# A change to a kernel

A Trainium2 kernel in raw Bass. Each change is traced through the code before it is run; then its result is given, and at the end why.

## The inputs

From the reference program:

~~~python
D_MODEL = 2048
BATCH = 1
SEQ = 256
DEPTH = 1
D_RNN = 2048
N_RNN_BLOCKS = 8
RNN_BLOCK = D_RNN // N_RNN_BLOCKS
CONV_WIDTH = 4
LRU_C = 8.0
N_Q_HEADS = 32
N_KV_HEADS = 4
HEAD_DIM = 64
Q_GROUP = N_Q_HEADS // N_KV_HEADS
WINDOW = 128
ATTN_BLOCK = 128
ROPE_THETA = 10000.0
D_FF = 4 * D_MODEL
RMS_EPS = 1e-6
NEG_INF = -1e30
IN_SPLITS = (D_RNN, D_RNN, N_Q_HEADS * HEAD_DIM, N_KV_HEADS * HEAD_DIM, N_KV_HEADS * HEAD_DIM, D_MODEL, D_MODEL)
IN_OFFSETS = tuple(int(o) for o in np.cumsum(IN_SPLITS)[:-1])
D_IN = int(sum(IN_SPLITS))
Q_CHUNK = 128
A_CONFIGS = ((128, 1), (512, 4), (2048, 16))
N_A_GROUPS = len(A_CONFIGS)
A_HEADS_PER_GROUP = 4
A_HEADS = N_A_GROUPS * A_HEADS_PER_GROUP
A_BLOCK = 128
B_HEADS = 8
MOBA_BLOCK = 256
MOBA_TOPK = 3
C_KV_HEADS = 3
C_GROUP = 4
C_HEADS = C_KV_HEADS * C_GROUP
CMP_STRIDE = 16
CMP_LEN = 2 * CMP_STRIDE
CMP_HIDDEN = 128
SLC_BLOCK = 64
SLC_TOPN = 16
WIN = 512
FORCE_SCORE = 1e9
N_HEADS = A_HEADS + B_HEADS + C_HEADS
def setup_inputs(seed=0):
    out = dict(first_inputs(seed))
    for name, value in second_inputs(seed + 1).items():
        if name != "x":
            out[name + "_2"] = value
    return out
def setup_inputs(seed=0):
    import zlib
    import numpy as np
    out = dict(_drawn_inputs(seed))
    spreads = {}
    factors = {'b_rg_a': 8.0,
     'b_rg_x': 8.0,
     'attn_sinks': 3.353,
     'norm_attn_2': 4.933,
     'conv_b_2': 6.184,
     'norm_mlp_2': 5.65}
    for name, (base, spread) in spreads.items():
        noise = np.random.default_rng([zlib.crc32(name.encode()), seed]).standard_normal(out[name].shape)
        drawn = base * np.exp(spread * noise) if base else spread * noise
        out[name] = __import__('jax').numpy.asarray(drawn.astype(out[name].dtype))
    for name, factor in factors.items():
        out[name] = (out[name] * factor).astype(out[name].dtype)
    return out
~~~

## The kernel

This version passes the check below. Parts that the changes do not touch are left out, as marked.

~~~python
from contextlib import ExitStack
import concourse.bass as bass
import numpy as np
from concourse import mybir
F32 = mybir.dt.float32
F32R = mybir.dt.float32r
I32 = mybir.dt.int32
ALU = mybir.AluOpType
ACT = mybir.ActivationFunctionType
AX = mybir.AxisListType
P = 128
S = 256
D = 2048
NC_D = D // P
EPS = 1e-6
HD = 64
QS = HD ** -0.5
NEG = -1e30
SUB = 16
HALF = SUB // 2
# ... lines 21 to 27 left out
SC = 384
JOB_C, JOB_A, JOB_B = 0, 12, 16
N_CMP = S // 16 - 1
CMP_LEN = 32
KV_C = 3
# ... lines 33 to 38 left out
U0, N_UNITS, T0 = {}, 0, {}
_t = 0
for _name, _n, _ in STREAM:
    U0[_name], T0[_name] = N_UNITS, _t
# ... lines 43 to 55 left out
        self.eng, self.sem, self.base, self.i, self.per, self.k = eng, sem, 0, 0, 0, 0
    def begin(self, i, per):
        self.i, self.per, self.k = i, per, 0
# ... lines 59 to 61 left out
    def flush(self):
        self.base, self.k = self.base + self.k, 0
    def mark(self, ins):
        self.k += 1
        ins.then_inc(self.sem, 1)
        return self.base + self.i * self.per + self.k
    def wait(self, value):
        self.eng.wait_ge(self.sem, value)
# ... lines 70 to 73 left out
def windows(t, part, n_part, col, dims):
    a = t[part:part + n_part, col:col + 1]
    return bass.AP(a.tensor, a.offset, [list(a.ap[0])] + [list(d) for d in dims])
def program(nc, dram):
    with ExitStack() as ctx:
        top = [(nc.sbuf_base + 31) // 32 * 32]
        def place(name, shape, dtype=F32, at=None):
            size = int(np.prod(shape[1:])) * 4
            off = top[0] if at is None else at
            if at is None:
                top[0] += (size + 31) // 32 * 32
            return nc.alloc_sbuf_tensor_at(name, shape, dtype, offset=off)
# ... lines 86 to 90 left out
        KB = 1024
        w_raw = place("w_raw", [P, 2, SUB * P])
        w2 = place("w2", [P, 4, 2, HALF * P], F32R)
        w_hi, w_lo = w2[:, :, 0, :], w2[:, :, 1, :]
        x = place("x", [P, NC_D, S])
        h2 = place("h2", [P, NC_D, 2, S], F32R)
        h_hi, h_lo = h2[:, :, 0, :], h2[:, :, 1, :]
        reg_d = region(64 * KB)
        reg_c = region(16 * KB)
# ... lines 100 to 108 left out
        gates = place("gates", [P, 2 * NC_D, S], at=reg_d + 32 * KB)
# ... lines 110 to 132 left out
        vv = place("vv", [P, 2, S], at=reg_e)
# ... lines 134 to 139 left out
        bias_a = place("bias_a", [P, 3, SC], at=reg_e + 9 * KB + 256)
# ... lines 141 to 155 stand in the diff
        bias_b = place("bias_b", [P, 3, SC], at=reg_k)
        par = place("par", [P, N_PARAM])
        const = place("const", [P, N_CONST])
        ones = place("ones", [P, P])
        tmp_all = place("tmp", [P, 6, 264])
        tmp = [tmp_all[:, j, :] for j in range(6)]
# ... lines 162 to 167 left out
        low = place("low", [P, 2, S], at=reg_k + 3 * KB)
        sinks = place("sinks", [P, 32])
# ... lines 170 to 175 stand in the diff
        pos_i = place("pos_i", [P, S], I32, at=reg_c)
        pos = place("pos", [P, S], at=reg_c + KB)
# ... lines 178 to 184 left out
        PS = ctx.enter_context(nc.psum_tensor("PS", [P, 8, 512], F32))
        def sem(name):
            return ctx.enter_context(nc.semaphore(name))
        def pcol(name, c, width=1):
            return par[:, bass.ds(PARAM_COLS[name] + c, width)]
        par_landed = sem("par_landed")
        small_landed = sem("small_landed")
        x_landed = [sem(f"x_landed{k}") for k in range(4)]
        late_landed = sem("late_landed")
        w_landed = [sem(f"w_landed{s}") for s in range(2)]
        hi_ready = sem("hi_ready")
        lo_ready = sem("lo_ready")
        half_done = sem("half_done")
        acc_free = sem("acc_free")
# ... lines 199 to 201 left out
        sq_ready = sem("sq_ready")
# ... lines 203 to 206 left out
        h_hi_ready = sem("h_hi_ready")
        h_ready = sem("h_ready")
        raw_hi = sem("raw_hi")
# ... lines 210 to 218 stand in the diff
        rows_mm = sem("rows_mm")
# ... lines 220 to 231 left out
        rg_evac = sem("rg_evac")
# ... lines 233 to 239 left out
        yr_ready = sem("yr_ready")
# ... lines 241 to 292 left out
        def units_done(u):
            return 4 + 2 * u + 2
        block = ctx.enter_context(nc.Block())
        @block.sync
        def _(sp):
# ... lines 298 to 363 left out
            for g in range(4):
                own = slice(4 * g, 4 * g + 4)
                sp.wait_ge(x_new, 32 + 4 * g + 4)
                sp.dma_start(dram["out"][:, own, :], qy[:, own, :]).then_inc(out_stored, 16)
            sp.wait_ge(out_stored, 64)
# ... lines 369 to 400 stand in the diff
            def add_squares(norm):
                n = NC_D * norm
                pool.wait_ge(sums_ready, norm)
                pool.wait_ge(sq_ready, n + 1)
                pool.tensor_copy(sq_sum[:], tmp[0][:, 0:S]).then_inc(ss_step, 1)
                def add(c, s):
                    pool.wait_ge(sq_ready, n + c + 1)
                    pool.wait_ge(ss_step, 2 + n + c)
                    pool.tensor_tensor(sq_sum[:], sq_sum[:], tmp[s][:, 0:S], ALU.add).then_inc(ss_step, 1)
# ... lines 410 to 502 left out
        def _(pe):
# ... lines 504 to 601 left out
            def pair_v(name, i, first, odd):
# ... lines 603 to 608 left out
                for s in range(2):
                    for hf in range(2):
                        pe.wait_ge(lo_ready, 4 + 2 * (U0[name] + 2 * i + s) + hf + 1)
                        for k in range(HALF // 2):
                            w0, w1 = (w[:, 2 * s + hf, k * S:(k + 1) * S] for w in (w_hi, w_lo))
                            c = HALF * s + HALF // 2 * hf + k
                            for th in range(2):
                                acc = PS[:, 5 * odd + th, 0:S]
# ... lines 617 to 619 left out
                                mm = pe.matmul(acc, a1, w0, start=False, stop=c == NC_D - 1)
                        mm.then_inc(half_done, 1)
            def sum_features(norm):
# ... lines 623 to 628 stand in the diff
                pe.matmul(PS[:, 7, 0:S], ones[:], sq_sum[:], start=True, stop=False)
# ... lines 630 to 633 left out
                pe.wait_ge(sq_ready, NC_D * (norm + 1))
                pe.matmul(PS[:, 7, 0:S], ones[:], tmp[1][:, 0:S], start=False, stop=True).then_inc(sums_ready, 1)
            def add_square(norm, c):
# ... lines 637 to 639 left out
                pe.wait_ge(sq_ready, NC_D * norm + c + 1)
                mm = pe.matmul(PS[:, 7, 0:S], ones[:], tmp[c % 2][:, 0:S], start=c == 0, stop=c == NC_D - 1)
                mm.then_inc(ss_step if c < NC_D - 1 else sums_ready, 1)
            def keep_busy(n, a, b):
                for _ in range(n):
                    pe.matmul(PS[:, 6, :], a, b, start=True, stop=True)
# ... lines 646 to 655 stand in the diff
                    s, hf = hx // 2, hx % 2
                    u = U0["RG"] + 2 * bh + s
                    pe.wait_ge(lo_ready, 4 + 2 * u + hf + 1)
# ... lines 659 to 665 stand in the diff
                                r0, r1 = (r[:, 8 * bh + 4 * hf + 2 * b + kk, :] for r in (d_hi, d_lo))
                                pe.matmul(acc, w0, r0, start=kk == 0, stop=False)
# ... lines 668 to 674 stand in the diff
                pe.wait_ge(rope_done, c + 1)
                pe.matmul(PS[:, 6 + s, 0:S], rot_t, tmp[s][:, 0:S], start=True, stop=True).then_inc(rot_ready, 1)
# ... lines 677 to 683 stand in the diff
            pair_v("V", 0, True, 1)
            def scores1(gp, tile):
# ... lines 686 to 690 left out
                for e in range(2):
                    lo, up = HD * e, HD * e + HD
                    mm = pe.matmul(PS[:, 2 + e, P:SC], q1s[lo:up, P:S], kt[lo:up, gp, :], start=True, stop=True)
                mm.then_inc(s1_ready, 1)
            def turn1(tile):
                pe.wait_ge(p1_ready, tile + 1)
                pe.wait_ge(pt1_ready, 2 + 2 * tile)
                for e in range(2):
                    for b in range(3):
                        mm = pe.transpose(PS[:, 4 + e, b * P:(b + 1) * P], sb1[:, e, b * P:(b + 1) * P], ident)
# ... lines 701 to 744 left out
            for var in range(4):
                mm = pe.matmul(PS[0:32, 2 + var, :], table[:], onehot[:, var, :], start=True, stop=True)
                if var < 3:
# ... lines 748 to 754 stand in the diff
            keep_busy(16, u_hi[:, 0, 0:P], u2[:, 0].rearrange("p a b -> p (a b)"))
# ... lines 756 to 762 stand in the diff
            for j in range(CMP_LEN):
                for br in range(2):
                    lo, up = HD * br, HD * br + HD
                    mm = pe.matmul(PS[:, 2 + br, 0:KV_C * N_CMP], cw1[lo:up, j, :],
                                   kpe[lo:up].rearrange("p v n j -> p (v n) j")[:, :, j],
                                   start=j == 0, stop=j == CMP_LEN - 1)
            mm.then_inc(hid_mm, 1)
# ... lines 770 to 772 left out
            for kv in range(KV_C):
                mm = pe.matmul(PS[0:N_CMP, 7, kv * HD:(kv + 1) * HD], hid[:, 1, kv * N_CMP:(kv + 1) * N_CMP],
# ... lines 775 to 936 left out
            for h in range(NC_D // 2):
                pe.wait_ge(acc_free, T0["OB"] + max(2, 2 * h))
                pe.wait_ge(lo_ready, 4 + 2 * U0["OB"] + h + 1)
                for j in range(2):
                    acc = PS[:, 2 * (h % 2) + j, 0:S]
                    for k in range(SUB_B):
                        sub = SUB_B * j + k
                        w0, w1 = (w[:, h % 4, sub * P:(sub + 1) * P] for w in (w_hi, w_lo))
                        pe.matmul(acc, w0, h_hi[:, 6 + k, :], start=k == 0, stop=False)
                        pe.matmul(acc, w0, h_lo[:, 6 + k, :], start=False, stop=False)
# ... lines 947 to 953 stand in the diff
# ... lines 954 to 959 left out
        def run_pairs(eng, name, trips, body, peel=False, link=None, per=0):
# ... lines 961 to 976 left out
        def _(act):
# ... lines 978 to 983 left out
            def half_hi(pair, s, hf, subs):
                n0, n1 = split_sizes(subs)
                n, off = (n0, 0) if hf == 0 else (n1, n0)
                if hf == 0:
                    act.wait_ge(w_landed[s], 16 * pair + 16)
                act.wait_ge(half_done, 4 * pair + 2 * s + hf + 1)
                act.activation(w_hi[:, 2 * s + hf, 0:n * P], w_raw[:, s, off * P:(off + n) * P], ACT.Copy)\
                    .then_inc(hi_ready, 1)
# ... lines 992 to 995 left out
            def next_hi(pair, s, subs, hf=None):
                at = (pair, 1) if s == 0 else (pair + 1, 0)
                for k in (0, 1) if hf is None else (hf,):
                    if subs:
                        half_hi(*at, k, subs)
# ... lines 1001 to 1030 left out
            def round_h(gain):
                with act.Fori(0, NC_D // 4) as i:
                    for s in range(4):
                        c = 4 * i + s
                        act.wait_ge(hv_ready, n_hv[0] + c + 1)
# ... lines 1036 to 1058 stand in the diff
                act.activation(d_hi[:, c, :], xr[:, c, :], ACT.Copy).then_inc(xr_hi, 1)
            def x_lower(c, s):
                act.wait_ge(half_done, units_done(U0["X"] + c))
                act.wait_ge(xr_ready, c + 1)
                act.activation(tmp[s][:, 3:3 + S], PS[:, s, S:2 * S], ACT.Copy).then_inc(x_low, 1)
            def tap(c, s):
# ... lines 1065 to 1112 stand in the diff
            act.preload_act_table(ACT.Exp)
            act.wait_ge(xr_lo, NC_D)
            def rope_in(c, s):
                act.wait_ge(half_done, units_done(U0["Q"] + c))
                act.wait_ge(rope_done, c + 1)
                act.activation(tmp[s][:, 0:S], PS[:, s, S:2 * S], ACT.Copy).then_inc(low_ready, 1)
            act.wait_ge(rg_evac, 2 + 8)
            with act.Fori(0, 8) as i:
                for s in range(2):
# ... lines 1122 to 1127 left out
                    act.activation(tmp[4 + s][:, 0:S], gates[:, c, :], ACT.Tanh).then_inc(lru_act, 1)
# ... lines 1129 to 1131 left out
            act.activation(gates[:, 0:NC_D, :], gates[:, 0:NC_D, :], ACT.Sqrt).then_inc(lru_mult, 1)
            rope_in(16, 0)
            next_hi(U0["Q"] // 2 + 8, 1, SUB)
# ... lines 1135 to 1142 stand in the diff
                act.activation(d_hi[:, c, :], tmp[4 + s][:, 0:S], ACT.Copy).then_inc(y_hi, 1)
            def body(i, n):
                for s in range(2):
                    c = 2 * i + s
                    first = isinstance(i, int)
# ... lines 1148 to 1167 stand in the diff
                act.wait_ge(o1_ready, 2 + tile)
                for e in range(2):
                    act.activation(pt1[:, e, :], PS[:, 4 + e, 0:SC], ACT.Copy).then_inc(pt1_ready, 1)
# ... lines 1171 to 1194 left out
            def body(i, n):
                for s in range(2):
# ... lines 1197 to 1202 stand in the diff
            def body(i, n):
                for s in range(2):
# ... lines 1205 to 1210 stand in the diff
            run_pairs(act, "MA", 8, body)
            act.preload_act_table(ACT.Sqrt)
# ... lines 1213 to 1251 left out
                def body(i, n):
                    for s in range(2):
                        c, name = 2 * i + s, f"DN{hx}"
                        pair = U0[name] // 2 + 2 * i + s
                        next_hi(pair, 0, n)
                        next_hi(pair, 1, n)
                        if hx:
                            act.wait_ge(acc_free, 2 + T0[name] + c + 1)
                            branch_square(c, s)
                            branch_gain("norm_mlp_post", c)
# ... lines 1262 to 1444 left out
                    def body(i, n):
                        for s in range(2):
                            pair = U0["FD0"] // 2 + 2 * i + s
                            next_hi(pair, 0, DN2_SUB)
                            next_hi(pair, 1, n if s else DN2_SUB)
# ... lines 1450 to 1452 left out
                    def body(i, n):
                        for s in range(2):
                            pair = U0["FD1"] // 2 + 2 * i + s
                            next_hi(pair, 0, DN2_SUB)
                            next_hi(pair, 1, n if s else DN2_SUB)
                            square_x("FD1", 2 * i + s, s)
                            act.activation(qy[:, 2 * i + s, :], x[:, 2 * i + s, :], ACT.Identity,
                                           scale=pcol("norm_final_2", 2 * i + s)).then_inc(out_scaled, 1)
# ... lines 1461 to 1464 left out
        def _(dve):
# ... lines 1466 to 1479 left out
            def half_lo(pair, s, hf, subs):
                n0, n1 = split_sizes(subs)
                n, off = (n0, 0) if hf == 0 else (n1, n0)
                slot = 2 * s + hf
                dve.wait_ge(hi_ready, 4 * pair + 2 * s + hf + 1)
                tt(w_lo[:, slot, 0:n * P], w_raw[:, s, off * P:(off + n) * P],
                   w_hi[:, slot, 0:n * P].bitcast(F32), ALU.subtract).then_inc(lo_ready, 1)
            def next_lo(pair, s, subs, hf=None):
                at = (pair, 1) if s == 0 else (pair + 1, 0)
                for k in (0, 1) if hf is None else (hf,):
                    if subs:
                        half_lo(*at, k, subs)
            def merge(out, s):
                return dve.tensor_reduce(out, PS[:, s, :].rearrange("p (a b) -> p b a", a=2), AX.X, ALU.add)
            n_norm, n_h, n_b = [0], [0], [0]
            rstd = tmp[3][:, 0:S]
# ... lines 1496 to 1503 stand in the diff
                bufs = [4, 0]
                def scaled(p, b):
                    dve.wait_ge(h_ready, n_h[0] + 2 * p + 2)
# ... lines 1507 to 1534 left out
            def add_branch(next_gain=None):
# ... lines 1536 to 1561 left out
                    add(NC_D // 2 - 1)
# ... lines 1563 to 1569 stand in the diff
                tt(w_lo[:, 2 * s + hf, :], w_raw[:, s, hf * HALF * P:(hf + 1) * HALF * P],
# ... lines 1571 to 1645 stand in the diff
            tap2 = link.mark(stt(last_t, tmp[1][:, 2:2 + S], conv_w(15, 2), last_t, ALU.mult, ALU.add))
            conv_lo(NC_D - 2)
            link.wait(tap2)
            link(stt(last_t, tmp[1][:, 1:1 + S], conv_w(15, 1), last_t, ALU.mult, ALU.add))
# ... lines 1650 to 1656 stand in the diff
            link(tt(lam[:, 4, :], lam[:, 2, :], lam[:, 3, :], ALU.mult))
# ... lines 1658 to 1661 left out
            link(stt(lam[:, 6, :], lam[:, 6, :], 1.0, lam[:, 4, :], ALU.add, ALU.mult))
# ... lines 1663 to 1669 stand in the diff
            c3 = float(np.float32(TWO_PI - c1 - c2))
# ... lines 1671 to 1675 left out
            for dst, turn in ((2, 0.0), (3, 0.25)):
# ... lines 1677 to 1680 left out
                link(stt(ang[:, dst, :], ang[:, 1, :], -c2, ang[:, dst, :], ALU.mult, ALU.add))
# ... lines 1682 to 1695 stand in the diff
            def gated_x(c):
                tt(gates[:, NC_D + c, :], gates[:, NC_D + c, :], xr[:, c, :], ALU.mult)
# ... lines 1698 to 1713 stand in the diff
                    next_lo(U0["Q"] // 2 + i, s, SUB)
# ... lines 1715 to 1718 left out
                    if more is False or not isinstance(i, int) or s:
                        dve.wait_ge(acc_free, 2 + T0["Q"] + c)
# ... lines 1721 to 1733 left out
            dve.wait_ge(acc_free, 2 + T0["Q"] + 16)
            rope(15, 1, qy[:, 15, :])
            join_q(16, 0)
# ... lines 1737 to 1743 stand in the diff
            def y_part(c, s):
                dve.wait_ge(y_hi, c + 1)
                tt(d_lo[:, c, :], tmp[4 + s][:, 0:S], d_hi[:, c, :].bitcast(F32), ALU.subtract).then_inc(y_lo, 1)
            def input(c):
                tt(gates[:, NC_D + c, :], gates[:, NC_D + c, :], gates[:, c, :], ALU.mult).then_inc(lru_in, 1)
            def recur(c, s):
# ... lines 1750 to 1758 stand in the diff
            def body(i, more):
                for s in range(2):
                    c, pair = 2 * i + s, U0["Y"] // 2 + i
                    first = more and isinstance(i, int)
                    next_lo(pair, s, SUB, 0)
                    recur(c, s)
# ... lines 1765 to 1772 stand in the diff
                        gate_y(c - 1, 1 - s)
            dve.wait_ge(lru_mult, 1)
            input(0)
            body(0, True)
# ... lines 1777 to 1784 stand in the diff
            next_lo(U0["V"] // 2, 1, SUB, 0)
# ... lines 1786 to 1813 left out
            for gp in range(2):
# ... lines 1815 to 1836 left out
                    body(i)
# ... lines 1838 to 1847 stand in the diff
                    dve.wait_ge(half_done, units_done(U0["MR"] + c))
                    dve.wait_ge(acc_free, T0["MR"] + c + 1)
                    link(merge(tmp[2 + s][:, 0:S], s))
                    tt(gates[:, c, :], tmp[2 + s][:, 0:S], tmp[s][:, 0:S], ALU.mult).then_inc(acc_free, 1)
            run_pairs(dve, "MR", 8, body, link=link, per=2)
            def mix_part(c, s):
                dve.wait_ge(mix_hi, c + 1)
                tt(d_lo[:, c, :], tmp[4 + s][:, 0:S], d_hi[:, c, :].bitcast(F32), ALU.subtract).then_inc(mix_lo, 1)
# ... lines 1856 to 1861 stand in the diff
                    if not isinstance(i, int) or i + s:
# ... lines 1863 to 1868 left out
                    tt(tmp[4 + s][:, 0:S], tmp[2][:, 0:S], gates[:, c, :], ALU.add).then_inc(mix_ready, 1)
            run_pairs(dve, "MA", 8, body, peel=True, link=link, per=2)
            mix_part(NC_D - 1, 1)
            def body(i, n):
                for s in range(2):
                    c = 2 * i + s
                    next_lo(U0["O"] // 2 + i, s, n)
                    dve.wait_ge(half_done, units_done(U0["O"] + c))
                    merge(qy[:, c, :], s).then_inc(acc_free, 1)
# ... lines 1878 to 1927 left out
                def body(i, n):
                    for s in range(2):
                        next_lo(U0[name] // 2 + i, s, n if s else subs_of[name])
# ... lines 1931 to 2110 left out
                def body(i, n):
                    for s in range(2):
                        c = 2 * i + s
                        pair = U0[name] // 2 + 2 * i + s
                        next_lo(pair, 0, subs_of[name])
                        next_lo(pair, 1, n if s else subs_of[name])
                        dve.wait_ge(half_done, units_done(2 * pair + 1))
                        link(tt(x[:, c, :], PS[:, s, S:2 * S], x[:, c, :], ALU.add))
                        tt(x[:, c, :], PS[:, s, 0:S], x[:, c, :], ALU.add).then_inc(acc_free, 1)
# ... lines 2120 to 2170 left out
        first = m % HD < HD // 2
# ... lines 2172 to 2223 left out
    for hx in range(2):
# ... lines 2225 to 2253 left out
    for hx in range(2):
# ... lines 2255 to 2272 left out
~~~

## The check

Each version is built for the chip and then run in the instruction-level simulator with its race detector on. The run must end, and the outputs must be finite and agree with the reference within bounds. A version can fail by a data race, a semaphore race, a deadlock, NaN or inf, wrong values, a read of memory that it has not written, or a refusal by the build. The simulator fills memory that was never written with NaN and refuses most reads of bytes that still belong to an earlier tile.

## Change 1, to the kernel above

~~~diff
--- before.py
+++ after.py
@@ -141,15 +141,14 @@
         sbc = place("sbc", [P, 2, 2, N_CMP], at=reg_e + 14 * KB)
         cmask = place("cmask", [P, 2, 2, N_CMP], at=reg_e + 14 * KB + 256)
         x_sq = place("x_sq", [P, NC_D, S], at=reg_d)
-        r2 = place("r2", [P, NC_D, 2, S], F32R, at=reg_d + 32 * KB)
-        r_hi, r_lo = r2[:, :, 0, :], r2[:, :, 1, :]
-        ht = place("ht", [P, 4, S], at=reg_c + 10 * KB)
         f2 = place("f2", [P, NC_D, 2, S], F32R, at=reg_c)
         f_hi, f_lo = f2[:, :, 0, :], f2[:, :, 1, :]
         reg_k = region(5 * KB)
         kt = place("kt", [P, 2, S], at=reg_k)
         sq_sum = place("sq_sum", [P, S], at=reg_k)
         rstd2 = place("rstd2", [P, S], at=reg_k + 2 * KB)
+        rstd_x = place("rstd_x", [P, S], at=reg_k + KB)
+        rstd_g = place("rstd_g", [P, S], at=reg_k + 3 * KB)
         cos = place("cos", [P, S], at=reg_k + 2 * KB)
         sin = place("sin", [P, S], at=reg_k + 3 * KB)
         is_reset = place("is_reset", [P, S], at=reg_k + 4 * KB)
@@ -170,6 +169,7 @@
         sp8 = place("sp8", [P, NC_D])
         eps = place("eps", [P, 1])
         small = place("small", [P, 64])
+        rstd_tok = place("rstd_tok", [P, 8])
         assert top[0] <= nc.sbuf_usable_end, (top[0], nc.sbuf_usable_end)
         ident = const[:, C_ID:C_ID + P]
         rot_t = const[:, C_ROT:C_ROT + P]
@@ -210,9 +210,12 @@
         raw_lo = sem("raw_lo")
         x_low = sem("x_low")
         x_scaled = sem("x_scaled")
-        rstd_ready = sem("rstd_ready")
-        ht_scaled = sem("ht_scaled")
-        ht_ready = sem("ht_ready")
+        y_low = sem("y_low")
+        y_scaled = sem("y_scaled")
+        gate_scaled = sem("gate_scaled")
+        tok_sums = sem("tok_sums")
+        tok_std = sem("tok_std")
+        tok_ready = sem("tok_ready")
         gain_scaled = sem("gain_scaled")
         branch_scaled = sem("branch_scaled")
         x_new = sem("x_new")
@@ -369,32 +372,10 @@
         @block.gpsimd
         def _(pool):
             pool.sem_inc(ss_step, 2)
-            for k in range(4):
-                own = slice(4 * k, 4 * k + 4)
-                pool.wait_ge(x_landed[k], 16)
-                pool.tensor_tensor(x_sq[:, own, :], x[:, own, :], x[:, own, :], ALU.mult).then_inc(sq_ready, 4)
+            pool.wait_ge(x_landed[3], 16)
             pool.dma_start(const[:], dram["const"]).then_inc(small_landed, 16)
             pool.dma_start(pos_i[:], dram["pos"].partition_broadcast(P)).then_inc(small_landed, 16)
             pool.dma_start(sinks[:], dram["sinks"].partition_broadcast(P)).then_inc(small_landed, 16)
-            def scaled_h(c):
-                pool.wait_ge(h_ready, c + 1)
-                pool.tensor_tensor(ht[:, c % 4, :], x[:, c, :], rstd2[:], ALU.mult).then_inc(ht_scaled, 1)
-            def gain_h(c):
-                pool.wait_ge(ht_scaled, c + 1)
-                pool.tensor_scalar(ht[:, c % 4, :], ht[:, c % 4, :], pcol("norm_mix_pre", c), None, ALU.mult)                    .then_inc(ht_ready, 1)
-            def lower_h(c):
-                pool.wait_ge(h_hi_ready, c + 1)
-                pool.tensor_tensor(h_lo[:, c, :], ht[:, c % 4, :], h_hi[:, c, :].bitcast(F32), ALU.subtract).then_inc(h_ready, 1)
-            pool.wait_ge(rstd_ready, 1)
-            scaled_h(0)
-            scaled_h(1)
-            gain_h(0)
-            for c in range(NC_D):
-                if c + 2 < NC_D:
-                    scaled_h(c + 2)
-                if c + 1 < NC_D:
-                    gain_h(c + 1)
-                lower_h(c)
             def free_last_square(norm):
                 pool.wait_ge(sums_ready, norm + 1)
                 pool.sem_inc(ss_step, 1)
@@ -623,6 +604,9 @@
                 if norm == 0:
                     pe.wait_ge(ss_step, 2 + NC_D)
                     pe.matmul(PS[:, 7, 0:S], ones[:], sq_sum[:], start=True, stop=True).then_inc(sums_ready, 1)
+                    for th in range(2):
+                        mm = pe.matmul(PS[:, 6, th:th + 1], sq_sum[:, th * P:(th + 1) * P], ones[:, 0:1], start=True, stop=True)
+                    mm.then_inc(tok_sums, 1)
                     return
                 pe.wait_ge(ss_step, 2 + NC_D * (norm + 1) - 1)
                 pe.wait_ge(std_ready, norm)
@@ -646,10 +630,9 @@
             def x_sums(i, s):
                 if isinstance(i, int) and s == 0:
                     sum_features(0)
-            pe.wait_ge(hi_ready, 1)
-            keep_busy(4, w_hi[:, 0, 0:P], w_hi[:, 0, 0:2 * S])
-            product("X", 16, r2, ready=(raw_lo, 0), mid=x_sums, joint=2)
-            pe.wait_ge(acc_free, 2 + T0["Q"])
+            pe.wait_ge(raw_lo, 1)
+            keep_busy(12, h_hi[:, 0, 0:P], h2[:, 0].rearrange("p a b -> p (a b)"))
+            product("X", 16, h2, ready=(raw_lo, 0), mid=x_sums, joint=2)
             with pe.Fori(0, 2) as bh:
                 pe.wait_ge(xr_lo, 8 * bh + 8)
                 for hx in range(4):
@@ -659,7 +642,7 @@
                     pe.wait_ge(rg_evac, 4 * bh + hx + 1)
                     for b in range(2):
                         for m in range(2):
-                            acc = PS[:, 2 * hf + b, m * S:(m + 1) * S]
+                            acc = PS[:, 2 + 2 * hf + b, m * S:(m + 1) * S]
                             for kk in range(2):
                                 sub = (b * 2 + m) * 2 + kk
                                 w0, w1 = (w[:, 2 * s + hf, sub * P:(sub + 1) * P] for w in (w_hi, w_lo))
@@ -668,7 +651,6 @@
                                 pe.matmul(acc, w0, r1, start=False, stop=False)
                                 mm = pe.matmul(acc, w1, r0, start=False, stop=kk == 1)
                     mm.then_inc(half_done, 1)
-            pe.wait_ge(rg_evac, 2 + 8)
             pe.wait_ge(small_landed, 48)
             def rotate(c, s):
                 pe.wait_ge(acc_free, 2 + T0["Q"] + c + 1)
@@ -677,7 +659,6 @@
             def rotate_mid(i, s):
                 if not (isinstance(i, int) and s == 0):
                     rotate(2 * i + s - 1, 1 - s)
-            pe.wait_ge(h_ready, 4 + NC_D)
             product("Q", 18, h2, mid=rotate_mid, peel=True)
             rotate(17, 1)
             product("Y", 16, h2)
@@ -748,7 +729,7 @@
                     keep_busy(3, d_hi[:, 0, 0:P], d2[:, 0].rearrange("p a b -> p (a b)"))
             mm.then_inc(rows_mm, 1)
             for hx in range(2):
-                product(f"UP{hx}", 32, h2, ready=None if hx else (h_ready, 4 + NC_D),
+                product(f"UP{hx}", 32, h2, ready=None if hx else (h_ready, 4),
                         norm=None if hx else 2, joint=3 if hx == 0 else 0)
                 product2(f"DN{hx}", 16, u2, (u_ready, 2 + FF1_H * hx))
             sum_features(3)
@@ -756,7 +737,7 @@
             for c in range(NC_D):
                 add_square(4, c)
             keep_busy(12, u_hi[:, 0, 0:P], u2[:, 0].rearrange("p a b -> p (a b)"))
-            product("C2", 12, h2, ready=(h_ready, 4 + 2 * NC_D), joint=3)
+            product("C2", 12, h2, ready=(h_ready, 4 + NC_D), joint=3)
             pair_v("VC", 0, True, 0)
             pe.wait_ge(consts2_landed, 64)
             pe.wait_ge(kpe_ready, KV_C)
@@ -947,7 +928,7 @@
                         mm = pe.matmul(acc, w1, h_hi[:, 6 + k, :], start=False, stop=k == SUB_B - 1)
                 mm.then_inc(half_done, 1)
             for hx in range(2):
-                product(f"FU{hx}", 44, f2, ready=None if hx else (h_ready, 4 + 3 * NC_D),
+                product(f"FU{hx}", 44, f2, ready=None if hx else (h_ready, 4 + 2 * NC_D),
                         norm=None if hx else 5)
                 product2(f"FD{hx}", 16, u2, (u_ready, 2 + 2 * FF1_H + FF2_H * hx), subs=DN2_SUB)
             sum_features(6)
@@ -1036,23 +1017,29 @@
                         act.activation(h_hi[:, c, :], tmp[(4, 5, 0, 1)[s]][:, 0:S], ACT.Identity, scale=pcol(gain, c))\
                             .then_inc(h_hi_ready, 1)
                 n_hv[0] += NC_D
-            def raw_high(c):
-                act.activation(r_hi[:, c, :], x[:, c, :], ACT.Identity, scale=pcol("norm_mix_pre", c)).then_inc(raw_hi, 1)
+            def raw_high(k):
+                act.wait_ge(x_landed[k], 16)
+                for c in range(4 * k, 4 * k + 4):
+                    act.activation(h_hi[:, c, :], x[:, c, :], ACT.Identity, scale=pcol("norm_mix_pre", c)).then_inc(raw_hi, 1)
+            def first_weights_hi(s, hf):
+                act.wait_ge(w_landed[s], 16)
+                act.activation(w_hi[:, 2 * s + hf, :], w_raw[:, s, hf * HALF * P:(hf + 1) * HALF * P], ACT.Copy)\
+                    .then_inc(hi_ready, 1)
+            def x_square(k):
+                own = slice(4 * k, 4 * k + 4)
+                act.activation(x_sq[:, own, :], x[:, own, :], ACT.Square).then_inc(sq_ready, 4)
             act.preload_act_table(ACT.Sqrt)
             act.wait_ge(par_landed, 16)
-            for k in range(2):
-                act.wait_ge(x_landed[k], 16)
-                for c in range(4 * k, 4 * k + 4):
-                    raw_high(c)
-            for hf in range(2):
-                for s in range(2):
-                    act.wait_ge(w_landed[s], 16)
-                    act.activation(w_hi[:, 2 * s + hf, :], w_raw[:, s, hf * HALF * P:(hf + 1) * HALF * P], ACT.Copy)\
-                        .then_inc(hi_ready, 1)
-            for k in range(2, 4):
-                act.wait_ge(x_landed[k], 16)
-                for c in range(4 * k, 4 * k + 4):
-                    raw_high(c)
+            raw_high(0)
+            raw_high(1)
+            first_weights_hi(0, 0)
+            x_square(0)
+            for s, hf in ((1, 0), (0, 1), (1, 1)):
+                first_weights_hi(s, hf)
+            raw_high(2)
+            raw_high(3)
+            for k in range(1, 4):
+                x_square(k)
             n_sq[0] += NC_D
             def conv_hi(c):
                 act.wait_ge(xr_ready, 2 + c + 1)
@@ -1065,48 +1052,45 @@
                 act.wait_ge(x_scaled, c + 1)
                 act.activation(tmp[2 + s][:, 0:S], tmp[s][:, 3:3 + S], ACT.Identity, scale=pcol("conv_w", 4 * c + 3),
                                bias=pcol("conv_b", c)).then_inc(tap_ready, 1)
-            def round_h_x(c, slot):
-                act.wait_ge(ht_ready, c + 1)
-                act.activation(h_hi[:, c, :], ht[:, slot, :], ACT.Copy).then_inc(h_hi_ready, 1)
-            def body(i, first=False, last=False):
+            def body(i):
                 for s in range(2):
                     c, pair = 2 * i + s, U0["X"] // 2 + i
-                    more = not last or s == 0
-                    if not first:
-                        x_lower(c, s)
-                        if more:
-                            half_hi(pair + 1, s, 0, SUB)
+                    x_lower(c, s)
+                    half_hi(pair + 1, s, 0, SUB)
                     tap(c, s)
-                    if more and (not first or s):
-                        half_hi(pair + 1, s, 1, SUB)
-                    if not first or s:
-                        conv_hi(c - 1)
-                    round_h_x(c, 2 * (i % 2) + s)
+                    half_hi(pair + 1, s, 1, SUB)
+                    conv_hi(c - 1)
             half_hi(1, 0, 0, SUB)
             x_lower(0, 0)
             half_hi(1, 0, 1, SUB)
             x_lower(1, 1)
             half_hi(1, 1, 0, SUB)
             deviation()
+            act.wait_ge(tok_sums, 1)
+            act.activation(rstd_tok[:, 0:2], PS[:, 6, 0:2], ACT.Sqrt, bias=eps[:, 0:1], scale=1.0 / D).then_inc(tok_std, 1)
             act.wait_ge(lam_exp_in, 1)
             act.activation(lam[:, 2, :], lam[:, 1, :], ACT.Exp).then_inc(lam_exp, 1)
-            body(0, first=True)
-            for i in range(1, 7):
+            tap(0, 0)
+            half_hi(1, 1, 1, SUB)
+            tap(1, 1)
+            conv_hi(0)
+            for i in range(1, 8):
                 body(i)
-            body(7, last=True)
+            act.preload_act_table(ACT.Sigmoid)
             conv_hi(NC_D - 1)
-            act.preload_act_table(ACT.Sigmoid)
-            with act.Fori(0, 2) as bh:
+            for bh in range(2):
                 for mat in range(2):
                     u, pair = U0["RG"] + 2 * bh + mat, U0["RG"] // 2 + bh
-                    next_hi(pair, mat, SUB)
                     for hf in range(2):
                         act.wait_ge(half_done, 4 + 2 * u + hf + 1)
                         for t in range(4):
                             c = 8 * bh + 4 * hf + t
-                            ins = act.activation(gates[:, 16 * mat + c, :], PS[:, 2 * hf + t // 2, t % 2 * S:(t % 2 + 1) * S],
+                            bank = 2 + 2 * hf + t // 2
+                            ins = act.activation(gates[:, 16 * mat + c, :], PS[:, bank, t % 2 * S:(t % 2 + 1) * S],
                                                  ACT.Sigmoid, bias=pcol("b_rg_x" if mat else "b_rg_a", c))
                         ins.then_inc(rg_evac, 1)
+                        if bh == 0 or mat == 0:
+                            half_hi(pair + 1, mat, hf, SUB)
             act.wait_ge(ang_ready, 1)
             act.activation(sin[:], ang[:, 2, :], ACT.Sin)
             act.activation(cos[:], ang[:, 3, :], ACT.Sin).then_inc(rope_tab, 1)
@@ -1135,8 +1119,12 @@
             act.preload_act_table(ACT.Gelu_apprx_tanh)
             rope_in(17, 1)
             act.wait_ge(rope_done, 2 + 18)
+            def y_lower(c, s):
+                act.wait_ge(half_done, units_done(U0["Y"] + c))
+                act.wait_ge(yr_ready, c + 1)
+                act.activation(tmp[s][:, 0:S], PS[:, s, S:2 * S], ACT.Copy).then_inc(y_low, 1)
             def gelu(c, s):
-                act.wait_ge(acc_free, 2 + T0["Y"] + c + 1)
+                act.wait_ge(y_scaled, c + 1)
                 act.activation(tmp[s][:, 0:S], tmp[s][:, 0:S], ACT.Gelu_apprx_tanh).then_inc(gelu_ready, 1)
             def round_y(c, s):
                 act.wait_ge(yr_ready, 2 + c + 1)
@@ -1148,20 +1136,25 @@
                     next_hi(U0["Y"] // 2 + i, s, n, 0)
                     if not first:
                         round_y(c - 2, s)
+                    if not first or s:
+                        y_lower(c - 1, 1 - s)
                     next_hi(U0["Y"] // 2 + i, s, n, 1)
                     if not first or s:
                         gelu(c - 1, 1 - s)
             run_pairs(act, "Y", 8, body, peel=True)
             next_hi(U0["V"] // 2, 0, SUB, 0)
             round_y(NC_D - 2, 0)
+            y_lower(NC_D - 1, 1)
             gelu(NC_D - 1, 1)
             next_hi(U0["V"] // 2, 0, SUB, 1)
             next_hi(U0["V"] // 2, 1, SUB, 0)
             round_y(NC_D - 1, 1)
             next_hi(U0["V"] // 2, 1, SUB, 1)
+            act.wait_ge(tok_ready, 1)
             act.wait_ge(half_done, units_done(U0["V"] + 1))
             for th in range(2):
-                act.activation(vv[:, th, :], PS[:, 5 + th, 0:S], ACT.Copy).then_inc(acc_free, 1)
+                act.activation(vv[:, th, :], PS[:, 5 + th, 0:S], ACT.Identity, scale=rstd_tok[:, 2 + th:3 + th])\
+                    .then_inc(acc_free, 1)
             act.preload_act_table(ACT.Exp)
             def copy_pt1(tile):
                 act.wait_ge(t1_ready, 2 + tile + 1)
@@ -1197,6 +1190,7 @@
                     c = 2 * i + s
                     next_hi(U0["MR"] // 2 + i, s, n)
                     act.wait_ge(acc_free, T0["MR"] + c + 1)
+                    act.wait_ge(gate_scaled, 2 * i + 2)
                     act.activation(tmp[s][:, 0:S], gates[:, c, :], ACT.Sigmoid).then_inc(sg_ready, 1)
                     act.activation(h_hi[:, c, :], qy[:, c, :], ACT.Copy).then_inc(ya_hi, 1)
             run_pairs(act, "MR", 8, body)
@@ -1205,6 +1199,7 @@
                     c = 2 * i + s
                     next_hi(U0["MA"] // 2 + i, s, n)
                     act.wait_ge(acc_free, T0["MA"] + c + 1)
+                    act.wait_ge(gate_scaled, NC_D + 2 * i + 2)
                     act.activation(tmp[s][:, 0:S], gates[:, NC_D + c, :], ACT.Sigmoid).then_inc(sg_ready, 1)
                     act.wait_ge(mix_ready, c + 1)
                     act.activation(d_hi[:, c, :], tmp[4 + s][:, 0:S], ACT.Copy).then_inc(mix_hi, 1)
@@ -1496,8 +1491,8 @@
             def inverse_deviation(out=rstd):
                 n_norm[0] += 1
                 dve.wait_ge(std_ready, n_norm[0])
-                dve.reciprocal(out, tmp[2][:, 0:S]).then_inc(rstd_ready, 1)
-                dve.wait_ge(rstd_ready, n_norm[0])
+                link(dve.reciprocal(out, tmp[2][:, 0:S]))
+                link.flush()
             rstd_twice = windows(tmp[3], 0, P, 0, [[0, 2], [1, S]])
             def normalise(gain, mid=None):
                 inverse_deviation()
@@ -1563,7 +1558,7 @@
                 n_b[0] += NC_D
             def raw_lower(c):
                 dve.wait_ge(raw_hi, c + 1)
-                stt(r_lo[:, c, :], x[:, c, :], pcol("norm_mix_pre", c), r_hi[:, c, :].bitcast(F32),
+                stt(h_lo[:, c, :], x[:, c, :], pcol("norm_mix_pre", c), h_hi[:, c, :].bitcast(F32),
                     ALU.mult, ALU.subtract).then_inc(raw_lo, 1)
             def first_weights(s, hf):
                 dve.wait_ge(hi_ready, 2 * hf + s + 1)
@@ -1571,75 +1566,66 @@
                    w_hi[:, 2 * s + hf, :].bitcast(F32), ALU.subtract).then_inc(lo_ready, 1)
             for c in range(8):
                 raw_lower(c)
-            first_weights(0, 0)
-            first_weights(1, 0)
+            for hf in range(2):
+                for s in range(2):
+                    first_weights(s, hf)
+            for c in range(8, NC_D):
+                raw_lower(c)
             dve.wait_ge(sq_ready, 8)
-            add_1 = link.mark(tt(x_sq[:, 0:4, :], x_sq[:, 0:4, :], x_sq[:, 4:8, :], ALU.add))
-            first_weights(0, 1)
-            first_weights(1, 1)
-            for c in range(8, 12):
-                raw_lower(c)
-            link.wait(add_1)
+            link(tt(x_sq[:, 0:4, :], x_sq[:, 0:4, :], x_sq[:, 4:8, :], ALU.add))
             dve.wait_ge(sq_ready, 12)
-            add_2 = link.mark(tt(x_sq[:, 0:4, :], x_sq[:, 0:4, :], x_sq[:, 8:12, :], ALU.add))
-            for c in range(12, NC_D):
-                raw_lower(c)
-            link.wait(add_2)
+            link(tt(x_sq[:, 0:4, :], x_sq[:, 0:4, :], x_sq[:, 8:12, :], ALU.add))
             dve.wait_ge(sq_ready, 16)
             link(tt(x_sq[:, 0:4, :], x_sq[:, 0:4, :], x_sq[:, 12:16, :], ALU.add))
             link(tt(x_sq[:, 0:2, :], x_sq[:, 0:2, :], x_sq[:, 2:4, :], ALU.add))
             tt(sq_sum[:], x_sq[:, 0, :], x_sq[:, 1, :], ALU.add).then_inc(ss_step, NC_D)
-            n_h[0] += NC_D
             def conv_lo(c):
                 dve.wait_ge(xr_hi, c + 1)
                 tt(d_lo[:, c, :], xr[:, c, :], d_hi[:, c, :].bitcast(F32), ALU.subtract).then_inc(xr_lo, 1)
-            def join_x_halves(c, s):
+            def join_halves(c, s):
                 dve.wait_ge(x_low, c + 1)
                 pad = tmp[s][:, 3:3 + S]
-                return tt(pad, PS[:, s, 0:S], pad, ALU.add)
+                tt(pad, PS[:, s, 0:S], pad, ALU.add).then_inc(acc_free, 1)
             def scale_x(c, s):
                 pad = tmp[s][:, 3:3 + S]
-                tt(pad, pad, rstd2[:], ALU.mult).then_inc(x_scaled, 1)
+                dve.wait_ge(acc_free, 2 + T0["X"] + c + 1)
+                tt(pad, pad, rstd_x[:], ALU.mult).then_inc(x_scaled, 1)
             def conv_w(c, k):
                 return pcol("conv_w", 4 * c + k)
-            def body(i, last=False):
+            def body(i):
                 for s in range(2):
                     c, pair = 2 * i + s, U0["X"] // 2 + i
                     pad, t2 = tmp[1 - s], tmp[3 - s][:, 0:S]
-                    more = not last or s == 0
-                    join_x_halves(c, s).then_inc(acc_free, 1)
+                    join_halves(c, s)
                     dve.wait_ge(tap_ready, c)
                     tap2 = link.mark(stt(t2, pad[:, 2:2 + S], conv_w(c - 1, 2), t2, ALU.mult, ALU.add))
-                    if more:
-                        half_lo(pair + 1, s, 0, SUB)
-                    dve.wait_ge(acc_free, 2 + T0["X"] + c + 1)
+                    half_lo(pair + 1, s, 0, SUB)
                     scale_x(c, s)
                     link.wait(tap2)
                     tap1 = link.mark(stt(t2, pad[:, 1:1 + S], conv_w(c - 1, 1), t2, ALU.mult, ALU.add))
                     conv_lo(c - 2)
-                    if more:
-                        half_lo(pair + 1, s, 1, SUB)
+                    half_lo(pair + 1, s, 1, SUB)
                     link.wait(tap1)
                     stt(xr[:, c - 1, :], pad[:, 0:S], conv_w(c - 1, 0), t2, ALU.mult, ALU.add).then_inc(xr_ready, 1)
-            join_x_halves(0, 0).then_inc(acc_free, 1)
+            join_halves(0, 0)
             half_lo(1, 0, 0, SUB)
-            join_x_halves(1, 1).then_inc(acc_free, 1)
+            join_halves(1, 1)
             half_lo(1, 0, 1, SUB)
             half_lo(1, 1, 0, SUB)
-            inverse_deviation(rstd2[:])
+            inverse_deviation(rstd_x[:])
             scale_x(0, 0)
             scale_x(1, 1)
             half_lo(1, 1, 1, SUB)
+            dve.wait_ge(tok_std, 1)
+            dve.reciprocal(rstd_tok[:, 2:4], rstd_tok[:, 0:2]).then_inc(tok_ready, 1)
             dve.wait_ge(tap_ready, 1)
             link(stt(tmp[2][:, 0:S], tmp[0][:, 2:2 + S], conv_w(0, 2), tmp[2][:, 0:S], ALU.mult, ALU.add))
             link(stt(tmp[2][:, 0:S], tmp[0][:, 1:1 + S], conv_w(0, 1), tmp[2][:, 0:S], ALU.mult, ALU.add))
             stt(xr[:, 0, :], tmp[0][:, 0:S], conv_w(0, 0), tmp[2][:, 0:S], ALU.mult, ALU.add).then_inc(xr_ready, 1)
             link.flush()
-            with dve.Fori(1, 7) as i:
+            with dve.Fori(1, 8) as i:
                 link.begin(i - 1, 4)
                 body(i)
-            link.begin(6, 4)
-            body(7, last=True)
             link.end(7)
             last_t = tmp[3][:, 0:S]
             dve.wait_ge(tap_ready, NC_D)
@@ -1650,7 +1636,6 @@
             stt(xr[:, 15, :], tmp[1][:, 0:S], conv_w(15, 0), last_t, ALU.mult, ALU.add).then_inc(xr_ready, 1)
             link.flush()
             conv_lo(NC_D - 1)
-            next_lo(U0["RG"] // 2, 0, SUB)
             dve.wait_ge(lam_exp, 1)
             link(ts(lam[:, 3, :], lam[:, 2, :], 2.0, None, ALU.add))
             link(dve.reciprocal(lam[:, 3, :], lam[:, 3, :]))
@@ -1663,7 +1648,7 @@
             link(ts(lam[:, 7, :], lam[:, 0, :], 0.0, 0.5, ALU.max, ALU.mult))
             link(tt(lam[:, 6, :], lam[:, 6, :], lam[:, 7, :], ALU.add))
             link(ts(sp8[:], lam[:, 6, :], 16.0, None, ALU.mult))
-            next_lo(U0["RG"] // 2, 1, SUB)
+            half_lo(U0["RG"] // 2 + 1, 0, 0, SUB)
             TWO_PI = 2 * np.pi
             c1 = 6.28125
             c2 = float(np.float32(np.round((TWO_PI - c1) * 2 ** 21) / 2 ** 21))
@@ -1682,14 +1667,18 @@
                 link(stt(ang[:, dst, :], ang[:, 1, :], -c3, ang[:, dst, :], ALU.mult, ALU.add))
                 if turn:
                     link(ts(ang[:, dst, :], ang[:, dst, :], np.pi / 2, None, ALU.add))
+                else:
+                    half_lo(U0["RG"] // 2 + 1, 0, 1, SUB)
                 ins = ts(ang[:, dst, :], ang[:, dst, :], edge, -edge, ALU.min, ALU.max)
                 if not turn:
                     link(ins)
             ins.then_inc(ang_ready, 1)
+            half_lo(U0["RG"] // 2 + 1, 1, 0, SUB)
             link(ts(is_reset[:], pos[:], 0.0, RESET, ALU.is_equal, ALU.mult))
             link.flush()
-            next_lo(U0["RG"] // 2 + 1, 0, SUB)
-            next_lo(U0["RG"] // 2 + 1, 1, SUB)
+            half_lo(U0["RG"] // 2 + 1, 1, 1, SUB)
+            half_lo(U0["Q"] // 2, 0, 0, SUB)
+            half_lo(U0["Q"] // 2, 0, 1, SUB)
             def log_decay(c):
                 r = gates[:, c, :]
                 stt(r, r, sp8[:, bass.ds(c, 1)], is_reset[:], ALU.mult, ALU.add).then_inc(lru_log, 1)
@@ -1698,16 +1687,21 @@
             def decay(c, s):
                 dve.wait_ge(lru_act, c + 1)
                 stt(gates[:, c, :], a_sq[:, c, :], 1.0, tmp[4 + s][:, 0:S], ALU.add, ALU.mult).then_inc(lru_pre, 1)
-            def rope(c, s, out):
+            def rope(c, s, out, last=False):
                 dve.wait_ge(rope_done, 2 + c)
                 link(tt(tmp[2][:, 0:S], tmp[s][:, 0:S], cos[:], ALU.mult))
                 dve.wait_ge(rot_ready, c + 1)
                 link(tt(tmp[3][:, 0:S], PS[:, 6 + s, 0:S], sin[:], ALU.mult))
+                if last:
+                    link(dve.tensor_copy(rstd_g[:], rstd_x[:]))
                 tt(out, tmp[2][:, 0:S], tmp[3][:, 0:S], ALU.add).then_inc(rope_done, 1)
             def join_q(c, s):
                 dve.wait_ge(low_ready, c + 1)
                 tt(tmp[s][:, 0:S], PS[:, s, 0:S], tmp[s][:, 0:S], ALU.add).then_inc(acc_free, 1)
             dve.wait_ge(rope_tab, 1)
+            tt(cos[:], cos[:], rstd_x[:], ALU.mult)
+            link(tt(sin[:], sin[:], rstd_x[:], ALU.mult))
+            link.flush()
             def body(i, more):
                 for s in range(2):
                     c = 2 * i + s
@@ -1737,7 +1731,7 @@
             next_lo(U0["Q"] // 2 + 8, 1, SUB)
             for t in range(2):
                 dve.wait_ge(acc_free, 2 + T0["Q"] + 17 + t)
-                rope(16 + t, t, kt[:, t, :])
+                rope(16 + t, t, kt[:, t, :], last=t == 1)
                 if t == 0:
                     join_q(17, 1)
             link.flush()
@@ -1750,9 +1744,12 @@
                 dve.wait_ge(yr_ready, c + 1)
                 dve.wait_ge(lru_in, c + 1)
                 dve.tensor_tensor_scan(tmp[2 + s][:, 0:S], a_lru[:, c, :], gates[:, NC_D + c, :], 0.0, ALU.mult, ALU.add)
-            def merge_y(c, s):
-                dve.wait_ge(half_done, units_done(U0["Y"] + c))
-                merge(tmp[s][:, 0:S], s).then_inc(acc_free, 1)
+            def join_y(c, s):
+                dve.wait_ge(y_low, c + 1)
+                tt(tmp[s][:, 0:S], PS[:, s, 0:S], tmp[s][:, 0:S], ALU.add).then_inc(acc_free, 1)
+            def scale_y(c, s):
+                dve.wait_ge(acc_free, 2 + T0["Y"] + c + 1)
+                tt(tmp[s][:, 0:S], tmp[s][:, 0:S], rstd_g[:], ALU.mult).then_inc(y_scaled, 1)
             def gate_y(c, s):
                 dve.wait_ge(gelu_ready, c + 1)
                 tt(tmp[4 + s][:, 0:S], tmp[2 + s][:, 0:S], tmp[s][:, 0:S], ALU.mult).then_inc(yr_ready, 1)
@@ -1765,8 +1762,10 @@
                     if more or s == 0:
                         input(c + 1)
                     if not first or s:
-                        merge_y(c - 1, 1 - s)
+                        join_y(c - 1, 1 - s)
                     next_lo(pair, s, SUB, 1)
+                    if not first or s:
+                        scale_y(c - 1, 1 - s)
                     if not first:
                         y_part(c - 2, s)
                     if not first or s:
@@ -1777,8 +1776,9 @@
             with dve.Fori(1, 7) as i:
                 body(i, True)
             body(7, False)
-            merge_y(NC_D - 1, 1)
+            join_y(NC_D - 1, 1)
             next_lo(U0["V"] // 2, 0, SUB, 0)
+            scale_y(NC_D - 1, 1)
             y_part(NC_D - 2, 0)
             gate_y(NC_D - 1, 1)
             next_lo(U0["V"] // 2, 0, SUB, 1)
@@ -1838,10 +1838,17 @@
                 link.end(8)
             out1(15)
             dve.memset(table[32:33, :], NEG).then_inc(table_ready, 1)
+            def scale_gates(p):
+                dve.wait_ge(acc_free, 2 + T0["MR"])
+                own = bass.ds(2 * p, 2)
+                tt(gates[:, own, :], gates[:, own, :], windows(rstd_g, 0, P, 0, [[0, 2], [1, S]]), ALU.mult)                    .then_inc(gate_scaled, 2)
+            scale_gates(0)
             def body(i, n):
                 for s in range(2):
                     c = 2 * i + s
                     next_lo(U0["MR"] // 2 + i, s, n)
+                    if s == 0:
+                        scale_gates(i + 1)
                     dve.wait_ge(ya_hi, c + 1)
                     tt(h_lo[:, c, :], qy[:, c, :], h_hi[:, c, :].bitcast(F32), ALU.subtract).then_inc(ya_lo, 1)
                     dve.wait_ge(sg_ready, c + 1)
@@ -1856,6 +1863,8 @@
             def body(i, n):
                 for s in range(2):
                     c = 2 * i + s
+                    if s == 0 and not isinstance(i, int):
+                        scale_gates(8 + i)
                     next_lo(U0["MA"] // 2 + i, s, n)
                     dve.wait_ge(sg_ready, NC_D + c + 1)
                     dve.wait_ge(half_done, units_done(U0["MA"] + c))
~~~

### Trace

1. Hunks in order.
- Placement: r2 and ht go. rstd_x lands at reg_k+1 KB, rstd_g at reg_k+3 KB, and rstd_tok adds 32 bytes.
- Semaphores: rstd_ready, ht_scaled and ht_ready go. y_low, y_scaled, gate_scaled, tok_sums, tok_std and tok_ready arrive.
- Pool: squares and the whole first normalisation go.
- PE: two token-sum matmuls into bank 6, X reads raw h2, RG moves from banks 0-3 to 2-5, three waits go, h_ready bases drop by 16.
- ACT: raw h_hi, squares, a new X/RG weight order, y_lower, scaled vv, gate_scaled waits.
- DVE: h_lo, link in the reciprocal, loop 1..7 for X, scaled cos/sin, join_y/scale_y, scale_gates.

2. Is the algebra whole? h2 now holds x·gain without rstd. X gets `rstd_x` in scale_x. Q and K get it through the scaled cos and sin. Y gets it in scale_y. V gets it per token from rstd_tok, and the gates in scale_gates. `sq_sum[:, th*P:(th+1)*P]` is stationary, so column th of bank 6 holds tokens th*128+p on partition p, the same layout as `PS[:, 5 + th, 0:S]`. All visible consumers are covered.

3. Startup. ACT rounds chunks 0-7, then issues first weights (0,0), square 0, (1,0), (0,1), (1,1). DVE waits `hi_ready` 2*hf+s+1 = 1,2,3,4 in the order (0,0),(1,0),(0,1),(1,1), which matches. sq_ready reaches 4,8,12,16 in chunk order and the adds wait for 8,12,16. The PE warm-up reads h_hi[0] and h_lo[0] after raw_lo 1, and that increment follows raw_hi 1, so both halves are written.

4. Could the sums deadlock? DVE sends ss_step before join_halves(0,0). PE runs sum_features(0), then the tok matmuls. ACT reaches deviation and tok_std before tap(0,0). DVE does the reciprocal and scale_x(0), scale_x(1), then waits for hi_ready 8. ACT supplies that after tap(0,0), which needs only x_scaled 1. DVE then waits tok_std 1, already sent. No cycle. Tap 0 overwrites tmp[2], the deviation, only after the linked reciprocal.

5. X loop. Trip i=1: ACT does x_lower(2,0), half_hi(2,0,0), tap 2, half_hi(2,0,1), conv_hi(1). DVE does join, half_lo(2,0,0), scale, conv_lo(0), half_lo(2,0,1), xr[1]. conv_hi(1) waits xr_ready 4, after hi is given. At i=4 the same order loads pair 5. Last trip i=7 loads pair 8, the first RG pair: half_hi(8,1,0) waits half_done 35 and unit 15 ends at 36. Four link marks per trip match begin(i-1, 4) and end(7).

6. RG. ACT after evacuation: bh=0 gives pair 9 slots 0 and 1; bh=1, mat 0 gives pair 10 slot 0, Q's first. DVE calls half_lo (9,0,0),(9,0,1),(9,1,0),(9,1,1),(10,0,0),(10,0,1), the same six. half_hi(9,0,0) waits 37, exactly RG unit 16 half 0. PE for u=18, hf=0 wants lo_ready 41 = 4+36+1. The angle work never blocks ACT's RG loop. Counts agree.

7. Do the removed PE waits expose a bank? `acc_free, 2+T0["Q"]` guarded banks 0 and 1; RG now sits in 2-5. `rg_evac, 10` guarded the return to 0 and 1; Q writes 0, 1 and the rotation 6, 7. Banks 2-5 return at V, scores1 and turn1, after Q units whose evacuation ACT performs behind its RG reads. The reuse `rg_evac` 4bh+hx+1 equals 2+(hx-2)+1+4bh, as before. Product's own acc_free waits are left out. Bank 6 is read by ACT before tok_std; DVE waits tok_std before the acc_free values that release rotate.

8. Pool removal. h_ready started at 4 (scaled_h(3) needed 4 with no lower_h before it... ) That last claim needs checking. In the old code scaled_h(2) precedes lower_h(0) and waits 3, so the start is at least 3; Q's old wait for 4+NC_D after sixteen increments fixes it at 4. New bases 4, 20 and 36 are each 16 lower, and n_h drops by 16 too. The h_hi_ready waiters in normalise are left out.

9. Does reg_k hold? kt covers 0-2 KB, so kt[:,1] is rstd_x, and sin is rstd_g. In rope(17), the linked sin product ends first, then `link(dve.tensor_copy(rstd_g[:], rstd_x[:]))` ends before kt[:,1] is written. rstd_x's earlier readers are all on DVE. sq_sum at 0-1 KB is read by the tok matmuls before tok_std, long before kt[:,0]. After cos, the sin multiply carries a waited mark; Vector is strict FIFO, and the Trainium skill's VectorE page says one intervening op or a semaphore removes the stale read.

10. rstd_g must live through MA. bias_b (0-4.5 KB) and low (3-5 KB) overlap it; their writers are left out. bias_b also covers kt, so it cannot be live in attention 1. The bias-row matmuls precede UP0 on PE. No printed line writes either during Y to MA.

11. Y. c=0: y_lower waits yr_ready 1 after rope_done 20, so tmp[0] is free. join_y(0) waits y_low 1, scale_y waits its own acc_free, gelu waits y_scaled 1. At c=5 ACT runs next_hi, round_y(3), y_lower(4), next_hi, gelu(4); DVE runs recur(5), input, join_y(4), next_lo, scale_y(4), y_part(3), gate_y(4). Tail: y_lower(15), join_y(15), next_lo, scale_y(15), gelu(15). Each wait has an earlier producer, and ACT and DVE never read bank s together.

12. Gates. p=0 comes before MR, p=1..8 in MR trips 0..7, p=9..15 in MA trips 1..7 where i is a register. The total is 32. ACT MR waits 2i+2, MA waits 18+2i, last 32. MA trip 0 needs 18, given at MR trip 7. Would an integer last trip in MA lose p=15? run_pairs is left out; ACT's Y body treats every integer i as the first trip, so a normally peeled last trip would break the passing code when the following sub count is equal. MA's next product O has no printed sign of differing. acc_free 2+T0["MR"] depends only on earlier units.

13. Operands. ACT reads a [P,1] SBUF scale; the broadcast view of rstd_g has the shape used for rstd_twice; a one-column fp32 matmul writes PSUM in 4-byte words. Growth is 32 bytes, and the total cannot be formed.

14. Weighing. No printed line gives a fault. The riskiest access is rstd_g over sin with kt[:,1] over rstd_x, closed by the linked copy inside rope(17). What remains open is hidden reuse of reg_k and the peeling in run_pairs. The forecast is a pass.

Verdict before the run: it passes the check (chance of passing: 80 in 100).

### Result

The version passed the check. It also gave the right result on a Trainium2 chip.

## Why change 1 passed

A near version deadlocked:

~~~text
DeadlockException: Deadlock detected!
simulate(): machine quiescent with 42 timeline(s) still parked — deadlock:
  core 0 I-10045: parked on SemWait { wait: SyncWait { sync_type: semaphore, id: 118, ant_name: Some("sums_ready"), wait_mode: sem_ge_imm, wait_value: Some(6), wait_reg: None }, receive_overhead_ns: 8 }
  core 0 I-13682: parked on SemWait { wait: SyncWait { sync_type: semaphore, id: 119, ant_name: Some("std_ready"), wait_mode: sem_ge_imm, wait_value: Some(6), wait_reg: None }, receive_overhead_ns: 7 }
[cut]
~~~

From that version to this one:

~~~diff
--- before.py
+++ after.py
@@ -929,5 +929,5 @@
                 mm.then_inc(half_done, 1)
             for hx in range(2):
-                product(f"FU{hx}", 44, f2, ready=None if hx else (h_ready, 4 + 3 * NC_D),
+                product(f"FU{hx}", 44, f2, ready=None if hx else (h_ready, 4 + 2 * NC_D),
                         norm=None if hx else 5)
                 product2(f"FD{hx}", 16, u2, (u_ready, 2 + 2 * FF1_H + FF2_H * hx), subs=DN2_SUB)
~~~

The change deletes Pool's whole first normalisation, and with it sixteen `h_ready` increments from `lower_h`. It also drops `n_h[0] += NC_D` on DVE. Waits that hold absolute counts do not shift by themselves, so each later base must fall by 16. UP0 goes from 20 to 4, C2 from 36 to 20, and FU0 from 52 to `(h_ready, 4 + 2 * NC_D)`, which is 36. With sixteen increments for each of the three remaining normalisations, the count ends at 52.

The near version differs only in that FU0 line, where it kept `4 + 3 * NC_D`. Its base of 52 is the final count, so a wait for any chunk beyond it, up to 68, can never be met. The printed message names `sums_ready` 6 and `std_ready` 6, not `h_ready`. That fits PE stopping inside the FU0 product, which carries `norm=5`: the sixth sum is never issued, so the sixth deviation is never formed. PE's own parked line is likely in the cut part, and the inside of `product` is left out.

The rule comes from the code: a `wait_ge` on a rising count needs that many increments to be issued. The `rstd_g` copy over `sin`, linked after the `sin` product and before the `kt[:, 1, :]` write, held too.

The trace in hindsight. Step 8 decided it: it lists the bases "4, 20 and 36", each 16 lower, and the fall of `n_h` by 16, and these recount correctly. The last step ranked the `rstd_g` copy as riskier, but the reason that closes the real risk is present.

Step 6 is false in "The angle work never blocks ACT's RG loop": `half_lo(U0["RG"] // 2 + 1, 1, 0, SUB)` stands behind the `ang_ready` increment on DVE. PE's second RG group waits for it, and ACT's evacuation waits for PE. It delays and makes no cycle in the run.

Steps 4, 7 and 10 leaned on left-out lines. Step 12 guessed at `run_pairs`; the pass settles that p=15 is scaled, and that no hidden writer of `reg_k` spoils `rstd_g`.

To carry over. When a change removes a block that increments a shared counting semaphore, recount the final total and check every later absolute wait on it, including one far from the edit such as FU0's.
